# A change to a kernel

A Trainium2 kernel in raw Bass. Each change is traced through the code before it is run; then its result is given, and at the end why.

## The inputs

From the reference program:

~~~python
D_MODEL = 1024
BATCH = 1
SEQ = 512
DEPTH = 2
N_MIXERS = 2
MIX_WIDTH = D_MODEL
X_WIDTH = D_MODEL // 4
N_X_HEADS = 4
X_HEAD_DIM = X_WIDTH // N_X_HEADS
SEQ_MIX_WIDTH = MIX_WIDTH - X_WIDTH
LIN_HEAD_DIM = 128
N_LIN_HEADS = SEQ_MIX_WIDTH // LIN_HEAD_DIM
CONV_WIDTH = 4
CHUNK = 64
SB_HEAD_DIM = 64
N_SB_HEADS = SEQ_MIX_WIDTH // SB_HEAD_DIM
SB_BLOCK = 128
N_MEM = 256
D_FF = 4 * D_MODEL
EPS = 1e-6
N_A_LAYERS = (DEPTH + 1) // 2
N_B_LAYERS = DEPTH // 2
IN_A = 4 * SEQ_MIX_WIDTH + 2 * N_LIN_HEADS + X_WIDTH
IN_B = 3 * SEQ_MIX_WIDTH + X_WIDTH
DEPTH_2 = 1
MEM_LEN = 256
POOL_WIDTH = D_MODEL // 2
POOL_WINDOWS = (2, 4, 8, 16)
POOL_GROUPS = len(POOL_WINDOWS)
POOL_GROUP_WIDTH = POOL_WIDTH // POOL_GROUPS
DIFF_HEADS = 4
DIFF_HEAD_DIM = 64
DIFF_V_DIM = 2 * DIFF_HEAD_DIM
Q_WIDTH = DIFF_HEADS * 2 * DIFF_HEAD_DIM
ATTN_WIDTH = DIFF_HEADS * DIFF_V_DIM
MIX_WIDTH_2 = POOL_WIDTH + ATTN_WIDTH
Q_BLOCK = 128
ROPE_THETA = 10000.0
CROSS_HEADS = 4
NORM_EPS = 1e-6
def setup_inputs(seed=0):
    out = dict(first_inputs(seed))
    for name, value in second_inputs(seed + 1).items():
        if name != "x":
            out[name + "_2"] = value
    return out
def setup_inputs(seed=0):
    import zlib
    import numpy as np
    out = dict(_drawn_inputs(seed))
    spreads = {}
    factors = {'mem_norm': 3.485,
     'dt_bias_a': 8.0,
     'g_mix_2': 8.0,
     'pool_scale_2': 8.0,
     'lambda_q1_2': 8.0,
     'lambda_k1_2': 8.0,
     'lambda_q2_2': 4.113,
     'lambda_k2_2': 8.0,
     'g_subln_2': 34.511,
     'g_cross_2': 8.0,
     'g_mem_2': 8.0,
     'g_mlp_2': 16.411,
     'g_final_2': 8.03}
    for name, (base, spread) in spreads.items():
        noise = np.random.default_rng([zlib.crc32(name.encode()), seed]).standard_normal(out[name].shape)
        drawn = base * np.exp(spread * noise) if base else spread * noise
        out[name] = jnp.asarray(drawn.astype(out[name].dtype))
    for name, factor in factors.items():
        out[name] = (out[name] * factor).astype(out[name].dtype)
    return out
~~~

## The kernel

This version passes the check below. Parts that the changes do not touch are left out, as marked.

~~~python
import numpy as np
import concourse.bass as bass
from concourse import mybir
from contextlib import ExitStack
F32 = mybir.dt.float32
F32R = mybir.dt.float32r
ALU = mybir.AluOpType
ACT = mybir.ActivationFunctionType
AX = mybir.AxisListType
P = 128
S = 512
D = 1024
KD = D // P
NB = S // P
MEM = 256
MB = MEM // P
# ... lines 17 to 76 left out
def program(nc, ws, xt_in, memt_in, memt2_in, par_in, con_in, rope_in, rcnt_in, out):
    ctx = ExitStack()
    with ctx:
        def sb(name, shape, dt=F32, scope=ctx, align=32):
            return scope.enter_context(nc.sbuf_tensor(name, shape, dt, align_bytes=align))
        sems = {}
# ... lines 83 to 86 left out
        RSC = sb("RSC", [P, NB])
# ... lines 88 to 90 left out
        MST = sb("MST", [P, 2, 4, NB])
        BG = sb("BG", [P, 12, NB])
        SC = sb("SC", [P, H_LIN, 8, NB])
# ... lines 94 to 103 left out
        XT = sb("XT", [P, KD, S])
# ... lines 105 to 107 left out
        Y = sb("Y", [P, KD, S])
# ... lines 109 to 118 left out
        PS = ctx.enter_context(nc.psum_tensor("PS", [P, 8, 512], F32))
        PSF = PS[:, :, :].rearrange("p b n -> p (b n)")
# ... lines 121 to 162 left out
        with ExitStack() as sc:
# ... lines 164 to 169 left out
            PA = sb("PA", [P, 2, 16 + S], scope=sc)
            LAM = sb("LAM", [P, 8], scope=sc)
            DST = sb("DST", [P, 5, 4 * NB], scope=sc)
            DMX = sb("DMX", [P, 2, 2, NB], scope=sc)
# ... lines 174 to 178 left out
        YF = Y[:, :, :].rearrange("p k n -> p (k n)")
        CONV_IN = [YF[:, 0:515], YF[:, 520:1035]]
        CONV_ACC = [YF[:, 1040:1552], YF[:, 1560:2072]]
        HALF = [YF[:, 2560 + 512 * e:3072 + 512 * e] for e in range(2)]
        HALFT = [YF[:, 1280 + 512 * e:1792 + 512 * e] for e in range(2)]
# ... lines 184 to 220 left out
        def blk(ap, b, n=P):
            return ap[:, b * n:(b + 1) * n]
# ... lines 223 to 265 left out
        def mlp_tiles(L):
            return (UPH, UPL, HH, HL) if L == 2 else (HH, HL, UPH, UPL)
        def head_bank(h):
            return 4 * (h % 2) + (2 if h < 2 else 0)
        POSTS = ["A.post", "A.post2", "B.post", "B.post2"]
# ... lines 271 to 280 stand in the diff
        SB_BASE = (2048, 0)
        SB_OUT = (7, 3)
        def diagonals(ap):
            return ap.rearrange("p (i x n) -> p x i n", i=2, x=5)[:, 3:5, :, :]
        def sb_at(h, i):
# ... lines 286 to 311 left out
        def _(pool):
# ... lines 313 to 341 left out
            sum_squares("mem", MEM)
# ... lines 343 to 350 left out
            def level_masks(g):
                for lv in range(6):
                    for e in range(3):
                        if lv == 0:
                            pool.wait_ge(sems["lt"], 3 * g + e + 1)
                        elif lv >= 2:
# ... lines 357 to 376 left out
            pool.wait_ge(sems["emptied_dve"], emptied("dve", U0["B.mlp"] + 31, 1))
# ... lines 378 to 381 left out
            pool.wait_ge(sems["ma_out"], 16)
            pool.dma_start(MX2[:, :, :], memt2_in).then_inc(sems["mem2_in"], 16)
            for t in range(8):
                pool.wait_ge(sems["emptied_dve"], emptied("dve", U0["C.qk"] + t // 2, t % 2))
# ... lines 386 to 395 left out
        def _(pe):
            I_ = con("ident")
            def mm(o, l, r, start, stop, **kw):
                return pe.matmul(o, l, r, start=start, stop=stop, **kw)
            def sum_tokens(name, nt=NB):
# ... lines 401 to 409 left out
                for b in range(nt):
                    last = mm(PS[:, 4, b:b + 1], blk(SQA[:, :], b), con("ones")[:, 0:1], b == 0, alone,
                              skip_group_check=True)
                if not alone:
                    pe.wait_ge(sems["sq"], m + 1)
                    for b in range(nt):
                        last = mm(PS[:, 4, b:b + 1], blk(SQ[:, m % 4, :], b), con("ones")[:, 0:1], False, True,
                                  skip_group_check=True)
# ... lines 418 to 517 left out
            def memory_rows(u, xh, xl, split=None):
                s = u % 2
                if u == 0:
                    for k in range(KD):
# ... lines 522 to 526 left out
                        for t in range(MB):
# ... lines 528 to 537 left out
                for t in range(MB):
# ... lines 539 to 549 left out
            def value_rows(u, beside):
                s, r = u % 2, u - U0["B.v"]
                pe.wait_ge(sems["lo"], u + 1)
                for t in range(NB):
                    p = 2 * r + t // 2
                    if t % 2 == 0 and p == 0:
                        pe.wait_ge(sems["emptied_dve"], emptied("dve", U0["B.qk"] + 5, 0))
                    elif t % 2 == 0 and p < 3:
                        pe.wait_ge(sems["emptied_dve"], emptied("dve", U0["B.memq"], p - 1))
                    elif t % 2 == 0:
# ... lines 560 to 562 left out
                    for k in range(KD):
                        mm(bank, HH[:, k, xs], WH[s][:, k, :], k == 0, False)
                        mm(bank, HL[:, k, xs], WH[s][:, k, :], False, False)
                        last = mm(bank, HH[:, k, xs], WL[s][:, k, :], False, k == KD - 1)
                        if t % 2 and k == KD - 1:
# ... lines 568 to 603 stand in the diff
                            weigh(i)
                return step
            def cross_attention(q, k, v):
                chunks = 2
                def scores(h):
                    e = h % 2
                    if h != 1:
                        pe.wait_ge(sems["emptied_dve"], emptied("dve", U0["C.cq"] + (2 if h == 0 else 3), 1))
                    if h >= 2:
                        pe.wait_ge(sems["ma_exp"], 4 * (8 + h - 1))
                    for b in range(NB):
                        for c in range(chunks):
                            last = mm(PSF[:, (4 * e) * 512 + b * MEM:(4 * e) * 512 + (b + 1) * MEM], blk(q(h, c), b), k(h, c),
                                      c == 0, c == chunks - 1)
                    last.then_inc(sems["ma_s"], 1)
                def turn(h):
                    e = h % 2
                    pe.wait_ge(sems["ma_p"], 16 + h + 1)
                    for b in range(NB):
                        for m in range(MB):
                            last = pe.transpose(PS[:, head_bank(h) + m, b * P:(b + 1) * P],
                                                PROB[e][:, b * MEM + m * P:b * MEM + (m + 1) * P], I_)
                    last.then_inc(sems["ma_tr"], 1)
                def weigh(h):
                    e = h % 2
                    pe.wait_ge(sems["ma_pt"], 16 + h + 1)
                    for c in range(chunks):
                        for m in range(MB):
                            last = mm(PS[:, head_bank(h) + c, :], v(h, c, m), blk(PROBT[e], m, 512), m == 0, m == MB - 1)
                    last.then_inc(sems["ma_o"], 1)
                scores(0)
                scores(1)
                for h in range(4):
                    if h + 2 < 4:
                        scores(h + 2)
                    turn(h)
                    if h:
                        weigh(h - 1)
                weigh(3)
            def turn_values(name):
                def fn(r):
                    for j in range(2):
                        t = 2 * r + j
                        vi = VIDX[name] + t
                        pe.wait_ge(sems["emptied_dve"], emptied("dve", U0[name] + r, j))
                        if vi >= 2:
                            pe.wait_ge(sems["vrow"], vi - 1)
                        for b in range(NB):
                            last = pe.transpose(PS[:, 5 + t % 2, b * P:(b + 1) * P], blk(Y[:, t % 2, :], b), I_)
# ... lines 653 to 694 left out
            def delta_net():
# ... lines 696 to 754 left out
                                pe.wait_ge(sems["at"], 3 * g + e + 1)
# ... lines 756 to 783 left out
                def recur(g):
                    for b in range(NB):
                        i = 9 * g + 3 * (b - 1)
                        if b:
                            for e in range(3):
                                n = 3 * g + e
                                pe.wait_ge(sems["st"], i + e + 1)
                                mm(PS[:, e, 0:P], blk(WT[e], b), STATE[:, e, :], True, True).then_inc(sems["sc_ws"], 1)
                                mm(PS[:, 5 + e, b * P:(b + 1) * P], STATE[:, e, :], blk(head(0, n), b), True, False)
                        else:
                            for e in range(3):
                                pe.wait_ge(sems["u_sb"], 3 * g + e + 1)
                                mm(PS[:, e, P:2 * P], blk(KDC[e], 0), blk(head(12, 3 * g + e), 0), True, True)                                    .then_inc(sems["sc_k"], 1)
# ... lines 797 to 803 left out
                        for e in range(3):
                            pe.wait_ge(sems["vn"], i + e + 1)
                            if b < NB - 1:
                                mm(PS[:, e, P:2 * P], blk(KDC[e], b), VN[e], True, True).then_inc(sems["sc_k"], 1)
# ... lines 808 to 857 left out
                pe.wait_ge(sems["emptied_dve"], emptied("dve", U0["A.gate"] + 2, 1))
                pe.wait_ge(sems["ma_out"], 8)
# ... lines 860 to 891 left out
            def stick_scores(n):
# ... lines 893 to 897 left out
                for x, h, i in ((0, 0, 4), (1, 1, 0), (2, 0, 0), (3, 1, 1), (4, 0, 1), (5, 1, 2), (6, 0, 2), (7, 1, 3),
# ... lines 899 to 903 left out
                    last = mm(stick_block(n, h, i), KB[hs, g, j * P:(j + 1) * P], QB[hs, g, t * P:(t + 1) * P], x < 3, False,
                              skip_group_check=True)
# ... lines 906 to 908 left out
            def stick_breaking():
                def tails(n):
                    e, c = n % 2, n % 2
                    pe.wait_ge(sems["sb_t"], n + 1)
                    for h in range(2):
                        if c == 0:
                            mm(stick_block(n, h, 0, 2), con("neg_ones"), TAIL[:, e, 256 * h:256 * h + 256], False, False,
                               skip_group_check=True)
                            mm(stick_block(n, h, 2), con("neg_ones"), SP[e][:, sb_at(h, 3):sb_at(h, 3) + P], False, False, skip_group_check=True)
                        else:
                            mm(stick_block(n, h, 0), con("neg_ones"), TAIL[:, e, 256 * h:256 * h + P], False, False,
                               skip_group_check=True)
                            mm(stick_block(n, h, 1, 2), con("neg_ones"), diagonals(SP[e])[:, h, :, :], False, False,
                               skip_group_check=True)
                    for o, w in ((0, 512), (512, 512), (1024, 256)):
                        last = mm(PSF[:, SB_BASE[e] + o:SB_BASE[e] + o + w], con("neg_tri"), SP[e][:, o:o + w], False, True,
                                  skip_group_check=True)
# ... lines 926 to 944 left out
            def layer_c_mixer():
                def scores(h):
                    if h:
                        pe.wait_ge(sems["df_exp"], 8 * h)
                    for c, b in ((0, 1), (1, 3), (0, 3), (1, 2), (0, 2), (1, 0), (0, 0), (1, 1)):
                        if b == 1 and c:
                            pe.wait_ge(sems["df_b"], h + 1)
                        last = mm(PSF[:, score_at(c, b):score_at(c, b) + DF_WID[b]], QC[64 * c:64 * c + 64, h, b * P:(b + 1) * P],
                                  KC[64 * c:64 * c + 64, h, 0:DF_WID[b]], True, True)
                        if b == 1:
                            last.then_inc(sems["df_s" if c else "df_b"], 1)
# ... lines 956 to 980 left out
                def turn(h, r):
# ... lines 982 to 989 left out
                def apply(h, r):
# ... lines 991 to 993 left out
                    for j in ((0,), (1, 3), (2,))[r]:
                        last = mm(PS[:, 6, j * P:S], VC[:, h, j, :], DAT[:, SB_OFF[j]:SB_OFF[j] + SB_WID[j]], r == 0, r == 2,
                                  skip_group_check=True)
# ... lines 997 to 999 left out
                pe.wait_ge(sems["emptied_dve"], emptied("dve", U0["C.gate"] + 3, 1))
# ... lines 1001 to 1029 left out
            def out_between_heads(u):
# ... lines 1031 to 1046 left out
                def head_factors(h):
                    for b in range(NB):
                        last = mm(PS[:, 4 + h, b * P:(b + 1) * P], COEF[:, NB * h + b:NB * h + b + 1].to_broadcast([P, P]),
                                  I_, True, True)
# ... lines 1051 to 1071 left out
            def turn_keys(L):
                pe.wait_ge(sems["emptied_act"], emptied("act", U0["AB"[L] + ".mem"], 1))
                for f in range(2):
                    for t in range(MB):
                        last = pe.transpose(PS[:, 5 + L, f * MEM + t * P:f * MEM + (t + 1) * P], KR[L][:, t, f * P:(f + 1) * P], I_)
# ... lines 1077 to 1082 left out
            sum_tokens("mem", MB)
# ... lines 1084 to 1089 left out
            def beside_gate(n):
                for t in (2 * n, 2 * n + 1):
# ... lines 1092 to 1094 left out
                    for b in range(NB):
                        c = NB * t + b if t < 6 else 256 + NB * (t - 6) + b
                        last = mm(PS[:, 6, c:c + 64], blk(SQ[:, t % 4, :], b), con("ones")[:, 0:64], True, True)
                    last.then_inc(sems["l2ss"], 1)
                if n == 0:
                    pe.wait_ge(sems["emptied_dve"], emptied("dve", U0["A.bg"], 1))
                    for b in range(NB):
                        last = pe.transpose(PS[:, 5, b * 12:(b + 1) * 12], blk(BGT[0:12, :], b), I_[0:12, 0:12])
# ... lines 1103 to 1106 left out
                if n == 4:
# ... lines 1108 to 1110 left out
                    for ty in range(3):
                        last = pe.transpose(PS[0:64, 5, P + ty * P:2 * P + ty * P], ROWS_IN[:, ty, :], I_)
                    last.then_inc(sems["rows_tr"], 1)
            memory_a = memory_beside(0, lambda h: MQ[(h % 2) * 64:(h % 2) * 64 + 64, h // 2, :],
                                     lambda h: KT_MEM[0][(h % 2) * 64:(h % 2) * 64 + 64, h // 2, :],
                                     lambda h, m: V_MEM[0][:, m, h * 64:h * 64 + 64], GATE_PLACES,
                                     lambda: pe.wait_ge(sems["emptied_dve"], emptied("dve", U0["A.memq"], 1)))
# ... lines 1118 to 1128 left out
            memory_b = memory_beside(1, lambda h: MQB[(h % 2) * 64:(h % 2) * 64 + 64, h // 2, :],
                                     lambda h: KT_MEM[1][(h % 2) * 64:(h % 2) * 64 + 64, h // 2, :],
                                     lambda h, m: V_MEM[1][:, m, h * 64:h * 64 + 64], VALUE_PLACES,
                                     lambda: pe.wait_ge(sems["emptied_dve"], emptied("dve", U0["B.memq"], 1)))
# ... lines 1133 to 1138 stand in the diff
            stick_breaking()
            projection("B.out", split="B.mix", order=(6, 7, 0, 1, 2, 3, 4, 5))
            finish_post("B.post", "B.mlp")
            mlp(1)
# ... lines 1143 to 1146 left out
            projection("C.gate", after=lambda r: (sum_tokens if r == 0 else spread_tokens)("mem2", MB) if r < 2 else None)
# ... lines 1148 to 1150 left out
            pe.wait_ge(sems["emptied_dve"], emptied("dve", U0["C.mem"] + 3, 1))
# ... lines 1152 to 1158 left out
        def _(act):
            def A(o, i, f, **kw):
                return act.activation(o, i, f, **kw)
            def split_hi(u, i=None, step=0):
# ... lines 1163 to 1166 left out
                A(WH[s][:, :, :], STG[s][:, :, :], ACT.Copy).then_inc(sems["hi"], 1)
            def split_hi_half(u, half):
                s = u % 2
                ks = slice(4 * half, 4 * half + 4)
                if half == 0:
                    act.wait_ge(sems[f"load{s}"], 16 * (u // 2 + s))
                    act.wait_ge(sems["tile"], 2 * u - 2)
                A(WH[s][:, ks, :], STG[s][:, ks, :], ACT.Copy).then_inc(sems["hi" if half else "hi0"], 1)
            def square(name, k, src, n=S):
# ... lines 1176 to 1178 left out
                elif m >= 4:
                    act.wait_ge(sems["sqa"], added(m - 4))
                A(SQ[:, m % 4, 0:n], src, ACT.Square).then_inc(sems["sq"], 1)
            def operand(q, sums, src, gain, ready, used=None, hh=HH, n=S, k0=0, k1=KD):
                if used is not None:
                    act.wait_ge(sems["tile"], 2 * used)
                for k in range(k0, k1):
                    ready(k)
                    A(hh[:, k, 0:n], src[:, k, 0:n], ACT.Copy, scale=par(gain, k)).then_inc(sems["hh"], 1)
                    square(sums, k, src[:, k, 0:n], n)
            def root(name, nt=NB):
                act.wait_ge(sems["ss"], sums_done(name))
                A(RT[:, 0:nt], PS[:, 4, 0:nt], ACT.Sqrt, scale=1.0 / D, bias=EPST[:, 0:1]).then_inc(sems["sqrt"], 1)
            def factor(name):
                act.wait_ge(sems["bc"], bcast_done(name))
                A(RS[:, :], PS[:, 4, :], ACT.Copy).then_inc(sems["rs"], 1)
            def units(name, norm=None, evac=None, behind=None, post=None):
                def fn(u, i, step):
                    first = u == U0[name] and i is None
                    if post and u == U0[name] + NU[name] - 1:
# ... lines 1199 to 1205 left out
                        A(Y[:, KD - 1, :], bank, ACT.Copy).then_inc(sems["emptied_act"], 1)
# ... lines 1207 to 1222 left out
            def memory_unit(u, dst, norm=None):
                if norm:
                    root(norm, MB)
                    split_hi(u + 2)
                    act.wait_ge(sems["rsc"], sums_done(norm))
                for t in range(MB):
                    act.wait_ge(sems["tile"], 2 * u + t + 1)
                    A(dst(t), PS[:, 2 * (u % 2) + t, 0:UC], ACT.Copy, scale=RSC[:, t:t + 1]).then_inc(sems["emptied_act"], 1)
# ... lines 1231 to 1238 left out
                    act.wait_ge(sems["emptied_dve"], emptied("dve", u, j, i, step))
# ... lines 1240 to 1263 left out
                        act.wait_ge(sems["emptied_dve"], emptied("dve", ub + 28 + r, k % 2))
# ... lines 1265 to 1272 left out
            def out_tile(name, sums):
                def evac(u, i, step, j):
                    k = 2 * (u - U0[name]) + j
                    act.wait_ge(sems["tile"], 2 * u + j + 1)
                    bank = PS[:, 2 * (u % 2) + j, :]
                    square(sums, k, bank)
                    A(Y[:, k, :], bank, ACT.Copy).then_inc(sems["emptied_act"], 1)
                return evac
# ... lines 1281 to 1303 stand in the diff
                    if i < 7:
                        half_soft(a, i + 1)
                    half_turned(a, i)
                    beside(i)
                    half_result(a, i, dst)
            def cross_attention(scale):
                def soft(h):
# ... lines 1311 to 1314 left out
                    for b in range(NB):
                        A(PROB[e][:, b * MEM:(b + 1) * MEM], PSF[:, 2048 * e + b * MEM:2048 * e + (b + 1) * MEM], ACT.Exp,
                          scale=scale, bias=MST[:, e, 1, b:b + 1], accum_out=MST[:, e, 2, b:b + 1]).then_inc(sems["ma_exp"], 1)
                def turned(h):
# ... lines 1319 to 1322 left out
                    A(PROBT[e], PSF[:, head_bank(h) * 512:head_bank(h) * 512 + 1024], ACT.Copy).then_inc(sems["ma_pt"], 1)
# ... lines 1324 to 1339 left out
            def mix_hi(q, k, src):
                A(HH[:, k, :], src, ACT.Copy).then_inc(sems["hh"], 1)
            def delta_net():
                def decay(g):
                    for e in range(3):
# ... lines 1345 to 1347 left out
                            act.wait_ge(sems["at"], n - 2)
                        for b in range(NB):
                            last = A(blk(DT[e], b), PS[:, 3 + e, b * P:(b + 1) * P], ACT.Exp, bias=SC[:, n, 4, b:b + 1])
                        last.then_inc(sems["d_exp"], 1)
                def copies(g, lv, e):
                    act.wait_ge(sems["lv_y"], 21 * g + 3 * lv + e + 1)
                    A(YT[e], PS[:, 3 + e, 0:256], ACT.Copy).then_inc(sems["lv_yc"], 1)
                def values(n):
                    act.wait_ge(sems["vr_mm"], n + 1)
                    act.wait_ge(sems["sc_dve"], 23)
                    for b in range(NB):
                        last = A(blk(QKV[:, 12 + n, :], b), PS[:, value_place(n), b * P:(b + 1) * P], ACT.Copy,
                                 scale=SC[:, n, 2, b:b + 1])
# ... lines 1361 to 1365 left out
                def last_level(g):
                    for e in range(3):
                        act.wait_ge(sems["lv_y"], 21 * g + 18 + e + 1)
                        A(YT[e][64:P], PS[64:P, 3 + e, 0:256], ACT.Copy).then_inc(sems["lv_yc"], 1)
                    for e in range(3):
                        n = 3 * g + e
                        act.wait_ge(sems["lv_p"], 18 * g + 15 + e + 1)
                        A(off_corner(QKV[:, 6 + n, :]), chunks(PS[0:64, e, 0:256]), ACT.Copy, scale=-1.0).then_inc(sems["xf"], 1)
                def solved(g):
                    for e in range(3):
                        n = 3 * g + e
                        act.wait_ge(sems["u_mm"], 2 * n + 1)
                        A(QKV[:, 12 + n, :], PS[:, e, :], ACT.Copy).then_inc(sems["u_sb"], 1)
                def outputs():
                    for e in range(3):
                        act.wait_ge(sems["o_mm"], e + 1)
                        A(QKV[:, e, :], PS[:, 5 + e, :], ACT.Copy).then_inc(sems["osq"], 1)
# ... lines 1383 to 1386 left out
                def roots(g):
                    act.wait_ge(sems["ow"], g + 1)
                    A(NRM[:, 0, :], NRM[:, 0, :], ACT.Sqrt, scale=1.0 / P).then_inc(sems["ort"], 1)
# ... lines 1390 to 1418 left out
                act.wait_ge(sems["ma_out"], 8)
# ... lines 1420 to 1428 left out
            def stick_size(n):
                e = n % 2
                act.wait_ge(sems["sb_z"], n + 1)
                if n >= 2:
                    act.wait_ge(sems["sb_rc"], n - 1)
                A(SP[e], PSF[:, SB_BASE[e]:SB_BASE[e] + SB_ALL], ACT.Abs).then_inc(sems["sb_az"], 1)
            def stick_exp(n):
                act.wait_ge(sems["sb_az"], n + 1)
                A(SP[n % 2], SP[n % 2], ACT.Exp, scale=-1.0).then_inc(sems["sb_e"], 1)
            def stick_log(n):
                act.wait_ge(sems["sb_e"], n + 1)
                A(SP[n % 2], SP[n % 2], ACT.Ln, bias=ONE1[:, 0:1]).then_inc(sems["sb_l"], 1)
            def stick_breaking():
# ... lines 1442 to 1444 left out
                for n in range(12):
# ... lines 1446 to 1449 left out
                    A(AW[e], PSF[:, SB_BASE[e]:SB_BASE[e] + SB_ALL], ACT.Exp).then_inc(sems["sb_a"], 1)
# ... lines 1451 to 1462 left out
            def pair_out(g):
                act.wait_ge(sems["sb_o"], 2 * g + 2)
                A(HH[:, g, :], PS[:, SB_OUT[g % 2], :], ACT.Copy).then_inc(sems["hh"], 1)
            def values(name, dst):
                def fn(r):
                    for j in range(2):
                        t = 2 * r + j
                        act.wait_ge(sems["vtr"], VIDX[name] + t + 1)
                        A(dst[:, t, :, :].rearrange("p b n -> p (b n)"), PS[:, 5 + t % 2, :], ACT.Copy).then_inc(sems["vrow"], 1)
# ... lines 1472 to 1485 left out
            for k in range(0, KD, 2):
                act.wait_ge(sems[f"first{k // 2}"], 16)
                A(WH[0][:, k:k + 2, :], STG[0][:, k:k + 2, :], ACT.Copy).then_inc(sems["hi"] if k == KD - 2 else sems["hi0"], 1)
                act.wait_ge(sems[f"mem_in{k // 2}"], 16)
                for kk in (k, k + 1):
                    A(MH[:, kk, :], MX[:, kk, :], ACT.Copy, scale=par("mem_norm", kk)).then_inc(sems["hh"], 1)
# ... lines 1492 to 1494 left out
            def stream_hi(k0, k1):
                act.wait_ge(sems[f"x_in{k0 // 4}"], 16)
                for k in range(k0, k1):
                    A(HH[:, k, :], XT[:, k, :], ACT.Copy, scale=par("pre_mix0", k)).then_inc(sems["hh"], 1)
            um = U0["A.mem"]
            def memory_tiles(u, dst):
                for t in range(MB):
                    act.wait_ge(sems["tile"], 2 * u + 2)
                    A(dst[:, t, :], early_bank(u, t), ACT.Copy,
                      scale=RSC[:, t:t + 1]).then_inc(sems["emptied_act"], 1)
# ... lines 1505 to 1517 left out
            A(KT_MEM[0][:, :, :].rearrange("p f n -> p (f n)"), PS[:, 5, :], ACT.Copy).then_inc(sems["kv_t"], 1)
# ... lines 1519 to 1523 left out
            A(KT_MEM[1][:, :, :].rearrange("p f n -> p (f n)"), PS[:, 6, :], ACT.Copy).then_inc(sems["kv_t"], 1)
            act.wait_ge(sems["par_in"], 16)
            def conv_tile(u, i, step, j):
                t = 2 * (u - U0["A.qkv"]) + j
                act.wait_ge(sems["emptied_dve"], emptied("dve", u, j, i, step))
# ... lines 1529 to 1531 left out
                A(CONV_ACC[j], CONV_IN[j][:, 0:S], ACT.Copy, scale=w).then_inc(sems["conv0"], 1)
# ... lines 1533 to 1541 left out
            def square_qk(t):
                if t >= 4:
                    act.wait_ge(sems["l2ss"], t - 3)
                elif t == 0:
# ... lines 1546 to 1548 left out
            def decays_1():
                act.wait_ge(sems["bg"], 1)
                A(sm[1], par("a_log", 0, 24), ACT.Exp).then_inc(sems["sc_act"], 1)
                A(sm[5], BG[:, 0:6, :].rearrange("p h b -> p (h b)"), ACT.Exp, scale=-1.0).then_inc(sems["sc_act"], 1)
                act.wait_ge(sems["sc_dve"], 2)
                A(sm[2], sm[2], ACT.Exp, scale=-1.0).then_inc(sems["sc_act"], 1)
                act.wait_ge(sems["sc_act"], 3)
                A(sm[2], sm[2], ACT.Ln, bias=ONE1[:, 0:1]).then_inc(sems["sc_act"], 1)
            def decays_2():
# ... lines 1558 to 1561 left out
                A(SC[:, :, 4, :], gc.rearrange("p (h b) -> p h b", b=NB), ACT.Copy, scale=-1.0).then_inc(sems["sc_act"], 1)
                A(row_in(0), twice, ACT.Copy).then_inc(sems["rows_in"], 1)
                A(row_in(1), twice, ACT.Exp).then_inc(sems["rows_in"], 1)
                A(sm[7], gc, ACT.Exp).then_inc(sems["sc_act"], 1)
                A(SC[:, :, 7, :], PS[:, 5, 96:120].rearrange("p (h b) -> p h b", b=NB), ACT.Exp).then_inc(sems["sc_act"], 1)
            def row_in(ty):
                return ROWS_IN[:, ty, :].rearrange("p (a n) -> p a n", a=2)[:, :, 0:24]
            def decays_3():
                act.wait_ge(sems["sc_dve"], 10)
                A(SC[:, :, 6, :], SMALL[:, 0, :].rearrange("p (h b) -> p h b", b=NB), ACT.Exp).then_inc(sems["sc_act"], 1)
            def beside_memory(i):
# ... lines 1573 to 1575 left out
                elif i == 1:
                    decays_1()
                elif i == 2:
                    split_hi(U0["A.gate"] + 2)
                elif i == 3:
                    square_qk(6)
                    square_qk(7)
                elif i == 4:
                    square_qk(8)
                    square_qk(9)
                elif i == 5:
                    decays_2()
                    split_hi(U0["A.out"])
                elif i == 6:
                    act.wait_ge(sems["rows_tr"], 1)
                    A(ROWS_HI.bitcast(F32R), PS[0:64, 5, P:4 * P], ACT.Copy).then_inc(sems["sc_act"], 1)
                    square_qk(10)
                    square_qk(11)
                elif i == 7:
# ... lines 1595 to 1600 left out
            act.wait_ge(sems["emptied_dve"], emptied("dve", U0["A.gate"] + 2, 1))
            A(LATE[:, :], con("causal_add"), ACT.Copy).then_inc(sems["late_in"], 1)
            A(IDENT4[:, :].rearrange("p (b n) -> p b n", b=NB), bc_blocks(con("ident")), ACT.Copy).then_inc(sems["late_in"], 1)
# ... lines 1604 to 1611 left out
            def value_tiles(r, j):
                u = U0["B.v"] + r
                act.wait_ge(sems["tile"], 2 * u + j + 1)
                for t in (2 * j, 2 * j + 1):
                    last = A(VB[:, 2 * r:2 * r + 2, t, :],
                             PS[:, value_bank(2 * r + j), (t % 2) * UC:(t % 2 + 1) * UC].rearrange("p (a n) -> p a n", a=2),
                             ACT.Copy, scale=RSC[:, t:t + 1])
                last.then_inc(sems["emptied_act"], 1)
            def beside_memory(i):
                if i == 1:
                    value_tiles(0, 0)
                elif i == 2:
                    value_tiles(0, 1)
                elif i == 3:
                    split_hi(U0["B.v"] + 2)
                elif i == 4:
# ... lines 1628 to 1642 stand in the diff
            A(WARM[:, :], EPST[:, :], ACT.Sqrt)
            units("B.out", evac=out_tile("B.out", "B.post"), post="B.post")
            operand("B.mlp", "B.mlp", XT, "pre_mlp1", lambda k: x_new("B.post", k), used=U0["B.mlp"])
            mlp(1)
            operand("C.in", "C.in", XT, "g_mix", lambda k: x_new("B.post2", k), used=U0["C.u"])
# ... lines 1648 to 1652 left out
                act.wait_ge(sems["emptied_dve"], emptied("dve", u, j))
                A(GC_[:, k, :], GC_[:, k, :], ACT.Sigmoid).then_inc(sems["sig"], 1)
            def memory_norm(r):
                if r == 0:
                    act.wait_ge(sems["mem2_in"], 16)
                    for k in range(KD):
                        square("mem2", k, MX2[:, k, :], MEM)
                elif r == 1:
                    root("mem2", MB)
                elif r == 2:
                    act.wait_ge(sems["bc"], bcast_done("mem2"))
                    A(RS2[:, :], PS[:, 4, 0:MEM], ACT.Copy).then_inc(sems["rs"], 1)
            units("C.gate", evac=gate_sig, behind=memory_norm)
            act.wait_ge(sems["lam"], 2)
            A(LAM[:, 2:4], LAM[:, 0:2], ACT.Exp).then_inc(sems["lam_act"], 1)
            act.wait_ge(sems["tile"], 2 * U0["C.mem"])
            for k in range(KD):
                A(MH2[:, k, :], MX2[:, k, :], ACT.Copy, scale=par("g_mem", k)).then_inc(sems["hh"], 1)
            def exponentials(h, c):
# ... lines 1672 to 1675 left out
                elif h >= 2:
                    act.wait_ge(sems["df_tr"], 3 * h - 3)
                for b in range(NB):
                    o, n = DF_OFF[b], DF_WID[b]
                    A((DP1 if c else DP0[h % 2])[:, o:o + n], PSF[:, score_at(c, b):score_at(c, b) + n], ACT.Exp, scale=64 ** -0.5,
                      bias=DMX[:, c, 1, b:b + 1], accum_out=DST[:, c, NB * h + b:NB * h + b + 1]).then_inc(sems["df_exp"], 1)
            def turned_weights(h, r):
# ... lines 1683 to 1686 left out
                A(DAT[:, 512 * r:512 * r + n], PS[:, 7, 0:n], ACT.Copy).then_inc(sems["df_at"], 1)
            def memory_values(r):
                act.wait_ge(sems["tile"], 2 * (U0["C.mem"] + r) + 2)
                act.wait_ge(sems["rsc"], sums_done("mem2"))
                for t in range(MB):
                    A(CV[:, t, UC * (r - 4):UC * (r - 3)], PS[:, 5, t * UC:(t + 1) * UC], ACT.Copy, scale=RSC[:, t:t + 1])\
# ... lines 1693 to 1698 left out
            for h in range(4):
# ... lines 1700 to 1714 left out
                A(QC[:, h, :], PS[:, 6, :], ACT.Copy)
# ... lines 1716 to 1718 left out
            A(RMSD, RMSD, ACT.Sqrt, scale=1.0 / P, bias=EPST[:, 0:1]).then_inc(sems["df_rt"], 1)
# ... lines 1720 to 1726 left out
                        lambda k: act.wait_ge(sems["emptied_dve"], emptied("dve", U0["C.out"] + k // 2, k % 2)),
# ... lines 1728 to 1739 left out
        def _(dve):
# ... lines 1741 to 1776 left out
            def scaled_to(dst, name):
                def evac(u, i, step, j):
                    t = 2 * (u - U0[name]) + j
                    o = dst(t) if i is None else dst(i * (2 * step) + t)
                    tt(o, PS[:, 2 * (u % 2) + j, :], RS[:, :], ALU.mult).then_inc(sems["emptied_dve"], 1)
                return evac
            def add_to(dst, name):
                def evac(u, i, step, j):
                    k = 2 * (u - U0[name]) + j
                    tt(dst[:, k, :], dst[:, k, :], PS[:, 2 * (u % 2) + j, :], ALU.add).then_inc(sems["emptied_dve"], 1)
                return evac
            def mlp(L):
                name = "ABC"[L] + ".mlp"
                ub = U0[name]
                dst = XT if L == 2 else Y
# ... lines 1792 to 1796 left out
                    stt(RR[:, t % 2, :], bank, 0.0, RS[:, :], ALU.max, ALU.mult).then_inc(sems["emptied_dve"], 1)
                    dve.wait_ge(sems["emptied_dve"], emptied("dve", u, j, i, step))
# ... lines 1799 to 1802 left out
                def down(u, i, step, t, j):
                    dve.wait_ge(sems["tile"], lin(2 * u + j + 1, 2 * step, i))
                    tt(dst[:, t, :], dst[:, t, :], PS[:, 2 * (u % 2) + j, :], ALU.add).then_inc(sems["emptied_dve"], 1)
# ... lines 1806 to 1834 left out
            def post_and_operand(post, gain, q, gain_in):
# ... lines 1836 to 1846 left out
                for k in range(KD):
                    dve.wait_ge(sems["y_scaled"], n + k + 1)
                    tt(XT[:, k, :], XT[:, k, :], PS[:, 5 + k % 2, :], ALU.add).then_inc(sems["x_new"], 1)
                    if k + 1 < KD:
                        scaled(k + 1)
# ... lines 1852 to 1860 stand in the diff
                e, n = i % 2, 8 * a + i
                dve.wait_ge(sems["ma_exp"], 2 * n + 2)
                dve.reciprocal(MST[:, e, 3, 0:2], MST[:, e, 2, 0:2]).then_inc(sems["ma_ri"], 1)
                dve.wait_ge(sems["ma_ri"], n + 1)
                p = HALF[e].rearrange("p (b m) -> p b m", b=2)
                tt(p, p, MST[:, e, 3, 0:2].unsqueeze(2).to_broadcast([P, 2, MEM]), ALU.mult).then_inc(sems["ma_p"], 1)
            def memory_half(a, i):
                half_normalise(a, i)
                if i + 1 < 8:
                    half_top(a, i + 1)
            def cross_attention(scale):
# ... lines 1872 to 1878 stand in the diff
                    dve.tensor_scalar(MST[:, e, 1, :], MST[:, e, 0, :], -scale, None, ALU.mult).then_inc(sems["ma_nm"], 1)
                def normalise(h):
                    e = h % 2
                    n = 16 + h
                    dve.wait_ge(sems["ma_exp"], 4 * n - 28)
                    dve.reciprocal(MST[:, e, 3, :], MST[:, e, 2, :]).then_inc(sems["ma_ri"], 1)
                    dve.wait_ge(sems["ma_ri"], n + 1)
                    p = PROB[e].rearrange("p (b m) -> p b m", b=NB)
                    tt(p, p, MST[:, e, 3, :].unsqueeze(2).to_broadcast([P, NB, MEM]), ALU.mult).then_inc(sems["ma_p"], 1)
# ... lines 1888 to 1899 left out
            def delta_net():
# ... lines 1901 to 1916 left out
                        tt(AT[e], PS[:, e, :], DT[e], ALU.mult).then_inc(sems["at"], 1)
# ... lines 1918 to 1961 left out
                def recur(g):
                    for b in range(NB):
                        i = 9 * g + 3 * (b - 1)
                        if b:
                            for e in range(3):
                                dve.wait_ge(sems["sc_ws"], i + e + 1)
                                tt(VN[e], blk(QKV[:, 12 + 3 * g + e, :], b), PS[:, e, 0:P], ALU.subtract).then_inc(sems["vn"], 1)
# ... lines 1969 to 2026 left out
            def stick_breaking():
                def softplus(n):
                    e, c = n % 2, n % 2
                    dve.wait_ge(sems["sb_l"], n + 1)
                    stt(SP[e], PSF[:, SB_BASE[e]:SB_BASE[e] + SB_ALL], 0.0, SP[e], ALU.max, ALU.add).then_inc(sems["sb_sp"], 1)
# ... lines 2032 to 2065 left out
                    tt(Y[:, t % 2, :], PS[:, 2 * (u % 2) + j, :], RS[:, :], ALU.mult).then_inc(sems["emptied_dve"], 1)
                return evac
            dve.wait_ge(sems["gains_in"], 16)
            for k in range(0, KD, 2):
# ... lines 2070 to 2076 left out
                operand_lo("mem", MX, "mem_norm", MH, ML, MEM, k, k + 2)
# ... lines 2078 to 2082 left out
            invert("mem", MB)
# ... lines 2084 to 2092 left out
                tt(CONV_IN[j][:, 3:3 + S], PS[:, 2 * (u % 2) + j, :], RS[:, :], ALU.mult).then_inc(sems["emptied_dve"], 1)
# ... lines 2094 to 2109 left out
                    tt(BGT[0:12, :], PS[0:12, 2 * (u % 2), :], RS[0:12, :], ALU.mult).then_inc(sems["emptied_dve"], 2)
# ... lines 2111 to 2129 left out
            def marks():
                one = con("ident")
                for pattern, c in (("p (h b) -> p h b", slice(0, 6)), ("p (h b) -> p b h", slice(8, 12))):
                    sc(dve.tensor_reduce(sm[2][:, c], one[:, 0:24].rearrange(pattern, b=NB), AX.X, ALU.add))
                    sc(dve.tensor_reduce(sm[3][:, c], one[:, 32:56].rearrange(pattern, b=NB), AX.X, ALU.add))
# ... lines 2135 to 2143 left out
            def decays_3():
                dve.wait_ge(sems["sc_act"], 7)
                sc(tt(hb(sm[0]), hb(PS[:, 5, 96:120]), SC[:, :, 4, :], ALU.add))
                sc(tt(SC[:, :, 5, :], hb(sm[2]), hb(sm[7]), ALU.mult))
            def rows():
# ... lines 2149 to 2155 stand in the diff
            def decays_4():
                dve.wait_ge(sems["l2ss"], 12)
                sc(dve.tensor_scalar(SC[:, :, 3, :], hb(PS[:, 6, 256:280]), EPS, P * P * EPS, ALU.add, ALU.mult))
            def gate_tile(u, i, step, j):
                t = 2 * (u - U0["A.gate"]) + j
                dve.wait_ge(sems["tile"], 2 * u + j + 1)
                tt(TMP[t // 3][t % 3][:, :], PS[:, 2 * (u % 2) + j, :], RS[:, :], ALU.mult).then_inc(sems["emptied_dve"], 1)
            half_top(0, 0)
            for r in range(NU["A.gate"]):
                u = U0["A.gate"] + r
                for i in ((0, 1, 2, 3), (4, 5, 6), (7,))[r]:
# ... lines 2167 to 2170 left out
                    elif i == 1:
                        decays_1()
                    elif i == 3:
                        decays_2()
                    elif i == 5:
# ... lines 2176 to 2198 left out
                    .then_inc(sems["emptied_dve"], 1)
# ... lines 2200 to 2211 left out
            for n in range(2):
                dve.tensor_tensor_reduce(out=PA[:, n, 64:128], in0=par(("lq1", "lq2")[n], 0, 64), in1=par(("lk1", "lk2")[n], 0, 64),
                                         scale=1.0, scalar=0.0, op0=ALU.mult, op1=ALU.add, accum_out=LAM[:, n:n + 1])\
# ... lines 2215 to 2217 left out
            def pool_windows(g):
# ... lines 2219 to 2223 left out
                    dve.wait_ge(sems["emptied_dve"], emptied("dve", U0["C.u"] + 1, 1))
                else:
                    dve.wait_ge(sems["pool_z"], g)
                for lv in range(g + 1):
                    dve.wait_ge(sems["pool_s"], before + lv)
                    dst = PA[:, lv % 2, :]
                    sh = 2 ** lv
                    tt(dst[:, 16:16 + S], src[:, 16:16 + S], src[:, 16 - sh:16 - sh + S], ALU.add).then_inc(sems["pool_s"], 1)
                    src = dst
# ... lines 2233 to 2282 left out
            def memory_keys(r):
                dve.wait_ge(sems["tile"], 2 * (U0["C.mem"] + r) + 2)
                dve.wait_ge(sems["rs"], copies_done("mem2"))
                tt(CK[:, 2 * r:2 * r + 2, :], PS[:, 5, :].rearrange("p (f n) -> p f n", f=2),
                   RS2[:, :].unsqueeze(1).to_broadcast([P, 2, MEM]), ALU.mult).then_inc(sems["emptied_dve"], 2)
# ... lines 2288 to 2424 left out
    def const(name, v, at=0):
# ... lines 2426 to 2454 left out
~~~

## The check

Each version is built for the chip and then run in the instruction-level simulator with its race detector on. The run must end, and the outputs must be finite and agree with the reference within bounds. A version can fail by a data race, a semaphore race, a deadlock, NaN or inf, wrong values, a read of memory that it has not written, or a refusal by the build. The simulator fills memory that was never written with NaN and refuses most reads of bytes that still belong to an earlier tile.

## Change 1, to the kernel above

~~~diff
--- before.py
+++ after.py
@@ -271,10 +271,18 @@
         FILL = (2, 5)
         PAIRED = ("A.mlp", "B.qk", "B.mlp", "C.u")
         VIDX = {"C.v": 0}
-        MEM_BANKS = ((4, 7), (3, 7))
-        GATE_PLACES = {"scores": 0, "turn": 8, "weigh": 12, "every": 5}
-        VALUE_PLACES = {"scores": 1, "turn": 16, "weigh": 24, "every": 10}
-        STICK_PLACE = 62
+        PAIR_SCORES = (((4, 0), (4, 256)), ((3, 256), (6, 256)))
+        PAIR_TURNED = 7
+        def pair_score(a, x):
+            bank, col = PAIR_SCORES[a][x]
+            return PS[:, bank, col:col + MEM]
+        def pair_scores(a):
+            if a == 0:
+                return PS[:, 4, :].rearrange("p (x n) -> p x n", x=2)
+            return PSF[:, 1024:4096].rearrange("p (x n) -> p x n", x=2)[:, :, 768:1024]
+        GATE_PLACES = {"scores": (0, 1), "turn": 8, "weigh": 12, "every": 5}
+        VALUE_PLACES = {"scores": (1, 1), "turn": 15, "weigh": 22, "every": 8}
+        STICK_PLACE = 72
         def value_bank(p):
             return (p + 2) % 3
         SB_BLOCKS = (((3, 0), (3, 1), (3, 2), (3, 3), (0, 0)), ((2, 0), (2, 1), (1, 0), (2, 2), (1, 1)))
@@ -568,36 +576,34 @@
                             last.then_inc(sems["tile"], 1)
                         beside(32 * r + 8 * t + k)
             def memory_beside(a, q, k, v, places, ready):
-                sbank, tbank = MEM_BANKS[a]
-                def scores(i):
-                    h, half = i // 2, i % 2
+                tbank = PAIR_TURNED
+                def scores(i, x):
+                    pair, b = i // NB, i % NB
                     if i:
                         pe.wait_ge(sems["ma_exp"], 2 * (8 * a + i))
                     else:
                         ready()
-                    for b in range(2):
-                        last = mm(PS[:, sbank, b * MEM:(b + 1) * MEM], blk(q(h), 2 * half + b), k(h), True, True)
-                    last.then_inc(sems["ma_s"], 1)
+                    h = 2 * pair + x
+                    mm(pair_score(a, x), blk(q(h), b), k(h), True, True).then_inc(sems["ma_s"], 1)
                 def turn(i):
                     pe.wait_ge(sems["ma_p"], 8 * a + i + 1)
                     if i:
                         pe.wait_ge(sems["ma_out"], 8 * a + i)
-                    for b in range(2):
-                        for m in range(MB):
-                            last = pe.transpose(PS[:, tbank, m * MEM + b * P:m * MEM + (b + 1) * P],
-                                                HALF[i % 2][:, b * MEM + m * P:b * MEM + (m + 1) * P], I_)
+                    for n in range(2 * MB):
+                        last = pe.transpose(PS[:, tbank, n * P:(n + 1) * P], blk(HALF[i % 2], n), I_)
                     last.then_inc(sems["ma_tr"], 1)
                 def weigh(i):
-                    h = i // 2
                     pe.wait_ge(sems["ma_pt"], 8 * a + i + 1)
                     for m in range(MB):
-                        last = mm(PS[64 * (h % 2):64 * (h % 2) + 64, tbank, 0:MEM], v(h, m), blk(HALFT[i % 2], m, MEM),
-                                  m == 0, m == MB - 1)
+                        for x in range(2):
+                            last = mm(PS[64 * x:64 * x + 64, tbank, 0:P], v(2 * (i // NB) + x, m), blk(HALFT[i % 2], MB * x + m),
+                                      m == 0, m == MB - 1, skip_group_check=True)
                     last.then_inc(sems["ma_o"], 1)
                 def step(n):
                     for i in range(8):
-                        if n == places["every"] * i + places["scores"]:
-                            scores(i)
+                        for x in range(2):
+                            if n == places["every"] * i + places["scores"][x]:
+                                scores(i, x)
                         if n == places["every"] * i + places["turn"]:
                             turn(i)
                         if n == places["every"] * i + places["weigh"]:
@@ -1133,6 +1139,7 @@
             def beside_values(n):
                 memory_b(n)
                 if n == STICK_PLACE:
+                    pe.wait_ge(sems["ma_exp"], 32)
                     stick_scores(0)
             for r in range(NU["B.v"]):
                 value_rows(U0["B.v"] + r, beside_values)
@@ -1281,23 +1288,21 @@
             def x_new(name, k):
                 act.wait_ge(sems["x_new"], 8 * POSTS.index(name) + k + 1)
             def half_soft(a, i):
-                sbank, e = MEM_BANKS[a][0], i % 2
+                e = i % 2
                 act.wait_ge(sems["ma_nm"], 8 * a + i + 1)
                 if i >= 2:
                     act.wait_ge(sems["ma_tr"], 8 * a + i - 1)
-                for b in range(2):
-                    A(HALF[e][:, b * MEM:(b + 1) * MEM], PS[:, sbank, b * MEM:(b + 1) * MEM], ACT.Exp, scale=64 ** -0.5,
-                      bias=MST[:, e, 1, b:b + 1], accum_out=MST[:, e, 2, b:b + 1]).then_inc(sems["ma_exp"], 1)
+                for x in range(2):
+                    A(HALF[e][:, x * MEM:(x + 1) * MEM], pair_score(a, x), ACT.Exp, scale=64 ** -0.5,
+                      bias=MST[:, e, 1, x:x + 1], accum_out=MST[:, e, 2, x:x + 1]).then_inc(sems["ma_exp"], 1)
             def half_turned(a, i):
                 act.wait_ge(sems["ma_tr"], 8 * a + i + 1)
                 if i >= 2:
                     act.wait_ge(sems["ma_o"], 8 * a + i - 1)
-                A(HALFT[i % 2], PS[:, MEM_BANKS[a][1], :], ACT.Copy).then_inc(sems["ma_pt"], 1)
+                A(HALFT[i % 2], PS[:, PAIR_TURNED, :], ACT.Copy).then_inc(sems["ma_pt"], 1)
             def half_result(a, i, dst):
-                h = i // 2
                 act.wait_ge(sems["ma_o"], 8 * a + i + 1)
-                A(dst[64 * (h % 2):64 * (h % 2) + 64, h // 2, (i % 2) * MEM:(i % 2 + 1) * MEM],
-                  PS[64 * (h % 2):64 * (h % 2) + 64, MEM_BANKS[a][1], 0:MEM], ACT.Copy).then_inc(sems["ma_out"], 1)
+                A(blk(dst[:, i // NB, :], i % NB), PS[:, PAIR_TURNED, 0:P], ACT.Copy).then_inc(sems["ma_out"], 1)
             def memory_halves(a, dst, beside):
                 half_soft(a, 0)
                 for i in range(8):
@@ -1628,15 +1633,13 @@
                     value_tiles(1, 0)
                 elif i == 5:
                     value_tiles(1, 1)
-                    stick_size(0)
-                elif i == 6:
-                    stick_exp(0)
-                elif i == 7:
-                    stick_log(0)
             act.preload_act_table_set("natural_log_exp_and_others")
             act.wait_ge(sems["rsc"], sums_done("B.in"))
             memory_halves(1, MO, beside_memory)
+            stick_size(0)
+            stick_exp(0)
             value_tiles(2, 0)
+            stick_log(0)
             value_tiles(2, 1)
             split_hi(U0["B.out"])
             stick_breaking()
@@ -1852,9 +1855,8 @@
                     operand_lo(q, XT, gain_in, k0=k, k1=k + 1)
             def half_top(a, i):
                 e, n = i % 2, 8 * a + i
-                dve.wait_ge(sems["ma_s"], n + 1)
-                dve.tensor_reduce(MST[:, e, 0, 0:2], PS[:, MEM_BANKS[a][0], :].rearrange("p (b m) -> p b m", b=2), AX.X, ALU.max)\
-                    .then_inc(sems["ma_max"], 1)
+                dve.wait_ge(sems["ma_s"], 2 * n + 2)
+                dve.tensor_reduce(MST[:, e, 0, 0:2], pair_scores(a), AX.X, ALU.max).then_inc(sems["ma_max"], 1)
                 dve.wait_ge(sems["ma_max"], n + 1)
                 dve.tensor_scalar(MST[:, e, 1, 0:2], MST[:, e, 0, 0:2], -(64 ** -0.5), None, ALU.mult).then_inc(sems["ma_nm"], 1)
             def half_normalise(a, i):
@@ -1872,7 +1874,7 @@
                 def top(h):
                     e = h % 2
                     n = 16 + h
-                    dve.wait_ge(sems["ma_s"], n + 1)
+                    dve.wait_ge(sems["ma_s"], 32 + h + 1)
                     dve.tensor_reduce(MST[:, e, 0, :], PSF[:, 2048 * e:2048 * e + 1024].rearrange("p (b m) -> p b m", b=NB),
                                       AX.X, ALU.max).then_inc(sems["ma_max"], 1)
                     dve.wait_ge(sems["ma_max"], n + 1)
@@ -2149,7 +2151,7 @@
                 dve.wait_ge(sems["sc_act"], 8)
                 lo = ROWS_HI[32:64]
                 sc(tt(lo.bitcast(F32R), PS[32:64, 5, P:4 * P], lo, ALU.subtract))
-                dve.wait_ge(sems["ma_s"], 8)
+                dve.wait_ge(sems["ma_s"], 16)
                 for ty in range(3):
                     sc(tt(chunks(ROWS[ty]), ROWS_HI[:, ty * P:(ty + 1) * P].unsqueeze(1).to_broadcast([64, NB, P]),
                           MARK.unsqueeze(2).to_broadcast([64, NB, P]), ALU.mult))
~~~

### Trace

1. Hunks in order.
   - Constants: `MEM_BANKS` gives way to `PAIR_SCORES` (A: bank 4 twice; B: banks 3 and 6, columns 256:512) and `PAIR_TURNED = 7`. The places change, and `STICK_PLACE` goes from 62 to 72.
   - PE `memory_beside`: one step is now two heads by one token block, with `ma_s` incremented twice per step.
   - PE `beside_values`: a new wait, `ma_exp` 32.
   - ACT `half_soft`, `half_turned`, `half_result`: the new layout.
   - ACT layer B: `stick_size/exp/log(0)` move behind `memory_halves`.
   - DVE `half_top`: waits `2 * n + 2` and reads `pair_scores(a)`.
   - DVE cross `top`: waits `32 + h + 1`.
   - DVE `rows`: waits `ma_s` 16.

2. Addresses. For a=1 the view `PSF[:, 1024:4096]` splits into two runs of 1536, and columns 768:1024 are kept. For x=0 that starts at 1024+768 = 1792, which is bank 3 column 256. For x=1 it starts at 2560+768 = 3328, which is bank 6 column 256. Both agree with `PAIR_SCORES[1]`. For a=0, bank 4 splits into 0:256 and 256:512. The operands are fp32 PSUM reads on VectorE and ScalarE, each instruction having one PSUM tensor input.

3. Data layout. Step i has pair i//4 and block i%4. HALF holds x at `x * MEM`, so `blk(HALF, n)` with n = 2x+m is head x, memory block m. Its transpose lands in column block n of bank 7, is copied whole to HALFT, and is read as `blk(HALFT[i % 2], MB * x + m)` against `v(2 * (i // NB) + x, m)`. The output is partitions 64x to 64x+63, columns 0:128. `half_result` stores all 128 partitions at `blk(dst[:, i // NB, :], i % NB)`. The old destination was `dst[64*(h%2).., h//2, tokens]`, the same place for each head and token. Steps 0 to 3 still fill pair 0, so partial counts keep their meaning. MST columns x=0,1 match the DVE's `0:2` reciprocal and multiply.

4. Is accumulation broken in `weigh` by two open groups in bank 7? The order is m=0,x=0; m=0,x=1; m=1,x=0; m=1,x=1, with start at m=0. The Trainium skill's PSUM page says a clearing matmul clears the bank only on the quadrants it writes. For x=0 these are quadrants 0 and 1, for x=1 quadrants 2 and 3, so neither clears the other.

5. Scores use contraction rows 0-63 for x=0 and 64-127 for x=1. Do two row tiles write one bank at once? That collision rule is on the PSUM page of the Trainium skill. In B the targets are banks 3 and 6, so they may run side by side. In A both target bank 4, but the places are `(0, 1)`: step i issues them at n = 5i and 5i+1. The gate projection's driver is left out; its places are meant to fall between projection steps, and the printed analogue runs three 128-row matmuls before each `beside`. Such full-height matmuls occupy both row groups, and matmuls complete in program order. The different choice for B, `(1, 1)` with two banks, is consistent with this. Each score is a single start/stop matmul, so clearing bits of the other half of bank 4 loses no data.

6. Counts. Step n=8a+i raises `ma_s` to 2n+2; both halves are in before the reduce. After A it is 16 and after B 32, so cross head h waits 33+h. `ma_exp` is still two per step: `scores(i, x)` waits 2(8a+i), all exponentials of the preceding step, which themselves follow its reduce through `ma_nm`. The scores are therefore not overwritten while read. Cross attention's `4 * (8 + h - 1)` still starts from 32. `ma_p`, `ma_tr`, `ma_pt`, `ma_o` and `ma_out` stay at one per step.

7. Layer A schedule: scores at 5i and 5i+1, turn at 5i+8, weigh at 5i+12. Turn(i) needs the result of i-1, whose weigh is at 5i+7. ACT issues `half_soft(i+1)` before `half_turned(i)`; its scores are at 5i+5 and 5i+6, before turn(i). Weigh(7) stays at 47 and the last scores are at 36. `rows` waits for 16, met at place 36, one place after the old condition.

8. Layer B: scores 8i+1, turn 8i+15, weigh 8i+22, n from 0 to 95. Turn(0) is at 15, weigh(0) at 22, turn(1) at 23. The tight trip is turn(6) at 63. It waits `ma_out` 14, so `half_result(5)`, which ACT issues after `value_tiles(1, 1)`. That waits for the tile of r=1, t=3, k=7, also n=63. Is that a cycle? The code does `last.then_inc(sems["tile"], 1)` and only then calls `beside`, so the tile is signalled first. Turn(4) at 47 waits only for `half_result(3)`, behind `split_hi(U0["B.v"] + 2)`, whose tiles end at 31. Turn(3) at 39 follows `value_tiles(0, 1)`, tile at 31. Turn(5) at 55 follows `value_tiles(1, 0)`, tile at 47. Last trip: scores(7) 57, weigh(6) 70, turn(7) 71, weigh(7) 78, all inside 95.

9. At n=72 PE waits `ma_exp` 32. `half_soft(7)` needs `ma_nm` 16, from scores at 57, and `ma_tr` 14, turn(5) at 55. ACT reaches it after `half_result(5)`, weigh at 62. Nothing needed comes after 72. Then `stick_scores(0)` writes from column 2048, 1280 wide: banks 4, 5 and the first half of bank 6. The new wait puts every bank 6 exponential, and transitively the reduce, before it.

10. Is bank 6 free at B's start? `ready` waits for B.memq's second `emptied_dve`. DVE's earlier reads of `PS[:, 5 + k % 2, :]` precede it in its FIFO, and the ACT read for `KT_MEM[1]` belongs to the setup phase. During `value_rows`, the banks are `(p + 2) % 3`, so 0 to 2; turns use 7. Apart from B's own scores and the stick scores of step 9, nothing printed uses bank 6 meanwhile.

11. Moved ACT work. `stick_size(0)` waits `sb_z` 1, raised around place 72, while the preceding `half_result(7)` needs place 78. Neither depends on the stick operations. PE at n=80 needs bank 1 back, from `value_tiles(1, 0)` in `beside(4)`, already issued. `stick_log(0)` follows `value_tiles(2, 0)`, whose tile is at 79; softplus merely starts later. SP's placement is left out, but its writes now come after all HALF work on ACT, a safer order than before.

12. Weighing: no fault follows from the printed lines. The riskiest access is B's score in bank 6, shared with the stick scores; `pe.wait_ge(sems["ma_exp"], 32)` closes it. Next is the tight place 63, closed by the tile increment ahead of `beside`. Remaining doubt lies in the left-out gate driver and DVE interleaving. The forecast is a pass.

Verdict before the run: it passes the check (chance of passing: 84 in 100).

### Result

The version failed with a data race.

~~~text
PsumBankConflict: PSUM bank conflict (core 0): PE WRITE(PS) and the earlier PE WRITE(PS) both use PSUM bank 4, partitions 0-31, and nothing orders them: the earlier instruction is PE instruction #718 and engine PE is only synchronized with PE instructions through #690. PSUM collision: two Tensor Engine matmuls from different row tiles (stationary operands at SBUF partitions 0 and 64, tiling mode 64x128) write the same PSUM bank quadrant (partitions 0-127 and 0-127) without ordering. The PE array runs different row tiles of one tiling mode concurrently; on trn2 this is NRT error 1004 (PSUM_COLLISION) at 4 or more fp32 columns per matmul and silently wrong sums at 1-2 columns.
Prior Instruction I-1148 :  PE Matmult wait:S[emptied_dve]>=20 out=[dt.float32@PS_set+2048:[[4096, 128], [1, 256]]] in=[dt.float32@KVM_set:[[2048, 64], [1, 256]], dt.float32@MQ_set:[[1024, 64], [1, 128]]] start_tensor_calc=True stop_tensor_calc=True tile_size=(64, 128) tile_position=(0, 0)  update:S[ma_s]++1
Current Instruction I-1153 :  PE Matmult wait:S[emptied_dve]>=20 out=[dt.float32@PS_set+2304:[[4096, 128], [1, 256]]] in=[dt.float32@KVM_set+131072:[[2048, 64], [1, 256]], dt.float32@MQ_set+65536:[[1024, 64], [1, 128]]] start_tensor_calc=True stop_tensor_calc=True tile_size=(64, 128) tile_position=(64, 0)  update:S[ma_s]++1
~~~

## Trying a fix

The message names two TensorE score writes to bank 4. The earlier, I-1148 (PE instruction #718), starts at 2048 = 4 * 512 from SBUF partition 0; the current I-1153 starts at 2304, column 256, from partition 64. These are heads x=0 and x=1 of one layer A step. `PAIR_SCORES[0]` puts both in one bank. In `scores(i, x)` both wait for the same `ma_exp` count or call the same `ready()`, so neither wait covers the first score; PE is synchronized only through #690. Step 5 relied on places `(0, 1)` and program order, which the check does not accept between row tiles. The repair can make x=1 wait for x=0's completion, already signalled by `ma_s` as 2i+1. Layer B uses banks 3 and 6, and `weigh` differs only in column tiles, so neither needs it.

~~~diff
--- before.py
+++ after.py
@@ -584,4 +584,6 @@
                     else:
                         ready()
+                    if a == 0 and x:
+                        pe.wait_ge(sems["ma_s"], 2 * i + 1)
                     h = 2 * pair + x
                     mm(pair_score(a, x), blk(q(h), b), k(h), True, True).then_inc(sems["ma_s"], 1)
~~~

Before step i's second score, `ma_s` stands at 2i, and its first score raises it to 2i+1, so the wait proves that write complete and cannot deadlock. The next step's first score already follows both through `ma_exp`. No count changes, and the DVE still waits for 2i+2. The remaining risk is a fault hidden behind this one: the moved stick work, bank 6 in layer B, or a left-out waiter on `ma_s`. A pass is likely. Chance of passing: 86 in 100.

The patched version passed the check.

The run confirms that waiting for the first score's `ma_s` increment orders the two writes to bank 4, and that no second fault lay behind it in the check; the patched version was not run on a chip. The patch cures the fault. It gives up the possible overlap of the two scores of one layer A step, and what PE issues behind the wait is held until the first score is complete; layer B keeps its own overlap, in banks 3 and 6. No other printed place needs mending.

## Why change 1 failed

The deciding rule is on the PSUM page of the Trainium skill: different row tiles must not write one bank and quadrant at the same time, and software must synchronise them. Disjoint columns do not help.

The old kernel wrote bank 4 from one head per step, and each next step waited on `ma_exp`.

On a chip, overlapping writes would collide (error 1004, as the page measured). Whether these two overlap is unclear: the work between I-1148 and I-1153 is not printed, and full-height matmuls there might keep them apart. Not run.

The trace in hindsight. Step 5 put the right question and closed it wrongly: "Such full-height matmuls occupy both row groups, and matmuls complete in program order." It relied on work assumed to lie between places 5i and 5i+1, although the gate driver was left out, and on B's different layout as a hint of intent. Neither is a wait.

Ordered completion does not exclude overlap. The TensorE page of the Trainium skill has matmuls on different row groups starting about 4 ns apart while still ending in program order.

The printed code showed it: both entries of `PAIR_SCORES[0]` name bank 4, `MQ[(h % 2) * 64:(h % 2) * 64 + 64, h // 2, :]` gives the two row tiles, and at x=1 `scores` only repeats the wait of x=0. The patched version adds the one wait that was missing.

Step 12's "no fault follows from the printed lines" is false for the same reason. It also ranked B's bank 6 access as the riskiest, where A's bank 4 pair was, and carried the left-out driver only as remaining doubt. The address and count arithmetic of steps 2, 6, 7 and 8 holds on recount.

To carry over. When a change makes two matmuls of one tiling mode with stationary operands at different start partitions (here 0 and 64) write the same PSUM bank and quadrants, look for a wait or an explicit drain that puts the second after the first one's completion, a wait either on its own semaphore or through a chain such as `ma_exp` here; spacing in issue order and disjoint columns do not replace it.
